# A change to a kernel

A Trainium2 kernel in raw Bass. Each change is traced through the code before it is run; then its result is given, and at the end why.

## The inputs

From the reference program:

~~~python
D_MODEL = 1024
BATCH = 1
SEQ = 1024
DEPTH = 1
GRID_W = 64
CTX_LEN = 256
D_RNN = D_MODEL
LRU_BLOCKS = 8
LRU_BLOCK_W = D_RNN // LRU_BLOCKS
LRU_CONV_W = 4
LRU_CONV_LEFT = 2
LRU_C = 8.0
NA_HEADS = 16
HEAD_DIM = 64
D_ATT = NA_HEADS * HEAD_DIM
NA_ROWS = 8
NA_COLS = 16
ROPE_BASE = 10000.0
D_FF = ((8 * D_MODEL // 3 + 127) // 128) * 128
FFN_CONV_W = 3
FFN_CONV_LEFT = 1
N_MOD = 6
EPS = 1e-6
NEG_INF = -1e30
IN_SPLITS = (D_RNN, D_RNN + D_ATT, D_RNN + 2 * D_ATT, 2 * D_RNN + 2 * D_ATT, 2 * D_RNN + 3 * D_ATT, 2 * D_RNN + 3 * D_ATT + D_MODEL)
IN_COLS = 2 * D_RNN + 3 * D_ATT + 2 * D_MODEL
CTX_KV_COLS = D_RNN + 2 * D_ATT
kernel_name = 'hybrid_rglru_natten_dit_block'
_drawn_inputs = setup_inputs
def setup_inputs(seed: int = 0) -> dict:
    key = jax.random.key(seed)
    ks = jax.random.split(key, 32)
    L = DEPTH
    def nrm(k, shape, scale):
        return jax.random.normal(k, shape, jnp.float32) * scale
    a0 = jax.random.uniform(ks[15], (L, 2, D_RNN), jnp.float32, 0.9, 0.999)
    return {
        'x': nrm(ks[0], (BATCH, SEQ, D_MODEL), 1.0),
        'c': nrm(ks[1], (BATCH, D_MODEL), 1.0),
        'ctx': nrm(ks[2], (BATCH, CTX_LEN, D_MODEL), 1.0),
        'c_ctx': nrm(ks[3], (D_MODEL,), 1.0),
        'w_mod': nrm(ks[4], (L, D_MODEL, N_MOD * D_MODEL), 0.5 * D_MODEL ** -0.5),
        'b_mod': nrm(ks[5], (L, N_MOD * D_MODEL), 0.02),
        'norm_mix_g': 1.0 + nrm(ks[6], (L, D_MODEL), 0.02),
        'norm_ffn_g': 1.0 + nrm(ks[7], (L, D_MODEL), 0.02),
        'w_in': nrm(ks[8], (L, D_MODEL, IN_COLS), D_MODEL ** -0.5),
        'lru_conv_w': nrm(ks[9], (L, LRU_CONV_W, D_RNN), LRU_CONV_W ** -0.5),
        'lru_conv_b': nrm(ks[10], (L, D_RNN), 0.02),
        'lru_wa': nrm(ks[11], (L, 2, LRU_BLOCKS, LRU_BLOCK_W, LRU_BLOCK_W), LRU_BLOCK_W ** -0.5),
        'lru_ba': nrm(ks[12], (L, 2, D_RNN), 0.02),
        'lru_wx': nrm(ks[13], (L, 2, LRU_BLOCKS, LRU_BLOCK_W, LRU_BLOCK_W), LRU_BLOCK_W ** -0.5),
        'lru_bx': nrm(ks[14], (L, 2, D_RNN), 0.02),
        'lru_lambda': jnp.log(a0) - jnp.log1p(-a0),
        'q_norm_g': 1.0 + nrm(ks[16], (L, HEAD_DIM), 0.02),
        'k_norm_g': 1.0 + nrm(ks[17], (L, HEAD_DIM), 0.02),
        'na_rpb': nrm(ks[18], (L, NA_HEADS, 2 * NA_ROWS - 1, 2 * NA_COLS - 1), 0.1),
        'w_rnn_out': nrm(ks[19], (L, D_RNN, D_MODEL), D_RNN ** -0.5),
        'w_na_out': nrm(ks[20], (L, D_ATT, D_MODEL), D_ATT ** -0.5),
        'w_out': nrm(ks[21], (L, D_MODEL, D_MODEL), D_MODEL ** -0.5),
        'w_up': nrm(ks[22], (L, D_MODEL, 2 * D_FF), D_MODEL ** -0.5),
        'ffn_conv_w': nrm(ks[23], (L, FFN_CONV_W, 2 * D_FF), FFN_CONV_W ** -0.5),
        'ffn_conv_b': nrm(ks[24], (L, 2 * D_FF), 0.02),
        'w_down': nrm(ks[25], (L, D_FF, D_MODEL), D_FF ** -0.5),
    }
def setup_inputs(seed=0):
    import zlib
    import numpy as np
    out = dict(_drawn_inputs(seed))
    spreads = {}
    factors = {'ctx': 4.167,
     'norm_mix_g': 8.0,
     'norm_ffn_g': 8.0,
     'lru_conv_b': 5.432,
     'lru_ba': 8.0,
     'lru_bx': 8.0,
     'q_norm_g': 8.0,
     'k_norm_g': 8.0,
     'na_rpb': 39.143,
     'ffn_conv_b': 8.0}
    for name, (base, spread) in spreads.items():
        noise = np.random.default_rng([zlib.crc32(name.encode()), seed]).standard_normal(out[name].shape)
        drawn = base * np.exp(spread * noise) if base else spread * noise
        out[name] = __import__('jax').numpy.asarray(drawn.astype(out[name].dtype))
    for name, factor in factors.items():
        out[name] = (out[name] * factor).astype(out[name].dtype)
    return out
~~~

## The kernel

This version passes the check below. Parts that the changes do not touch are left out, as marked.

~~~python
from contextlib import ExitStack
import numpy as np
import concourse.bass as bass
from concourse import mybir
F32 = mybir.dt.float32
F32R = mybir.dt.float32r
ALU = mybir.AluOpType
ACT = mybir.ActivationFunctionType
AX_X = mybir.AxisListType.X
P = 128
D = 1024
KC = D // P
T = 1024
C = 256
N = C + T
GW = 64
HD = 64
PAIRS = KC
# ... lines 19 to 22 left out
FC = FF // P
UP_UNITS = 2 * FC
EPS = 1e-6
NEG = -1e30
HALF = 512
# ... lines 28 to 32 left out
    last = None
    for k in range(chunks):
        pe.matmul(out, w_hi(k), x_hi(k), start=(k == 0), stop=False)
        pe.matmul(out, w_hi(k), x_lo(k), start=False, stop=False)
        last = pe.matmul(out, w_lo(k), x_hi(k), start=False, stop=(k == chunks - 1))
    return last
def build(nc, xT, ctxT, svec, c_rows, w_modk, w_shiftT, w_modT, b_mod, gains, w_fm, w_qkv, lru_w, lru_p, qk_g, rpb,
          w_mix, w_ff, w_down, ffn_p, consts, outT, yr_d, yn_d, smr_d, smn_d, x1_d, h_d, bias_d):
    with ExitStack() as top:
        def sem(name):
            return top.enter_context(nc.semaphore(name))
        def sbuf(stack, name, shape, dt=F32):
            return stack.enter_context(nc.sbuf_tensor(name, shape, dt))
        def psum(stack, name, shape):
            return stack.enter_context(nc.psum_tensor(name, shape, F32))
        mod = sbuf(top, "mod", [P, 6 * KC, 2])
        gain = sbuf(top, "gain", [P, 2, KC])
        bm = sbuf(top, "bm", [P, 6 * KC])
        ones = sbuf(top, "ones", [P, 1])
        ident = sbuf(top, "ident", [P, P])
        eps = sbuf(top, "eps", [P, 1])
        lrup = sbuf(top, "lrup", [P, 11, KC])
        decay = sbuf(top, "decay", [P, 2, 2, KC])
        raw = sbuf(top, "raw", [P, 3, 1024])
        wh = sbuf(top, "wh", [P, 2, KC, P], F32R)
        wl = sbuf(top, "wl", [P, 2, KC, P], F32R)
        weights = (raw, wh, wl, [sem(f"raw_in{s}") for s in range(3)], sem("w_hi"), sem("w_lo"))
        every = psum(top, "banks", [P, 8, HALF])
        banks = (every[:, 0:4, :].rearrange("p (a b) c -> p a (b c)", a=2),
                 every[:, 4:7, :].rearrange("p a c -> p (a c)"), every[:, 7, :])
# ... lines 63 to 68 left out
        setup_block(nc, sem, sbuf, xT, ctxT, svec, c_rows, w_modk, w_shiftT, gains, b_mod, lru_p, consts, w_fm, w_qkv,
                    mod, bm, gain, ones, ident, eps, lrup, decay, xnh, xnl, qh, ql, weights, banks)
        ab.close()
        mix_first = (sem("c_first_in"), sem("c_w_hi"), sem("c_w_lo"), sem("c_full"))
        ffn_first = ([sem(f"d_raw_in{s}") for s in range(4)], sem("d_w_hi"), sem("d_w_lo"))
        with ExitStack() as cd:
            yh = sbuf(cd, "yh", [P, KC, T], F32R)
            yl = sbuf(cd, "yl", [P, KC, T], F32R)
            with ExitStack() as rest:
                sbuf(rest, "rest_of_tokens", [P, 2 * KC * C])
                mixer_sync, mixer_pool, mixer_pe, mixer_act, mixer_dve, mixer_over = mixer_programs(
                    nc, sem, sbuf, w_fm, w_qkv, lru_w, qk_g, rpb, bias_d, consts, w_mix,
                    eps, lrup, decay, xnh, xnl, qh, ql, weights, banks, yh, yl, yr_d, yn_d, smr_d, smn_d, mix_first)
            with ExitStack() as stream:
                x1 = sbuf(stream, "x1", [P, KC, T])
                sc = sbuf(stream, "sc", [P, D])
                total = sbuf(stream, "total_x1", [P, T])
                merge_sync, merge_pool, merge_pe, merge_act, merge_dve, merge_over = merge_programs(
                    nc, sem, sbuf, xT, w_mix, w_ff, c_rows, w_modT, bm, mod, sc, total, x1, x1_d, yh, yl, yn_d, smr_d,
# ... lines 88 to 94 stand in the diff
                def _(sp):
                    mixer_sync(sp)
                    merge_sync(sp)
                    ffn_sync(sp)
# ... lines 99 to 118 left out
SEGS = ((0, C), (C, C + HALF), (C + HALF, N))
# ... lines 120 to 124 left out
def setup_block(nc, sem, sbuf, xT, ctxT, svec, c_rows, w_modk, w_shiftT, gains, b_mod, lru_p, consts, w_fm, w_qkv,
                mod, bm, gain, ones, ident, eps, lrup, decay, xnh, xnl, qh, ql, weights, banks):
    raw, wh, wl, raw_in, w_hi, w_lo = weights
    TB = N // P
    with ExitStack() as st:
# ... lines 130 to 132 left out
        total = sbuf(st, "total", [P, N])
# ... lines 134 to 138 left out
        gm = sbuf(st, "gm", [P, 2, KC])
        la = sbuf(st, "la", [P, 6, 2, KC])
        mrow = sbuf(st, "mrow", [P, 3, HALF])
        rms = sbuf(st, "rms", [P, 3, TB])
        power = sbuf(st, "power_a", [P, 1])
# ... lines 144 to 147 left out
        ss = gf[:, 0:TB]
        rs = lower[:, 0:N]
# ... lines 150 to 159 left out
        squared = sem("a_squared")
        summed = sem("a_summed")
        mean_done = sem("a_mean")
        mean_square = sem("a_mean_square")
        root_done = sem("a_root")
        rstd_done = sem("a_rstd")
        spread = sem("a_spread")
# ... lines 167 to 169 left out
        scaled = sem("a_scaled")
        hi_done = sem("a_hi")
        lo_done = sem("a_lo")
# ... lines 173 to 175 left out
        flat = lambda a, s: a[:, s, :, :].rearrange("p k c -> p (k c)")
# ... lines 177 to 402 left out
BIAS_ALL = 28
# ... lines 404 to 406 left out
def mixer_programs(nc, sem, sbuf, w_fm, w_qkv, lru_w, qk_g, rpb, bias_d, consts, w_mix,
                   eps, lrup, decay, xnh, xnl, qh, ql, weights, banks, yh, yl, yr_d, yn_d, smr_d, smn_d, mix_first):
    with ExitStack() as st:
        raw, fh, fl, raw_in, w_hi, w_lo = weights
# ... lines 411 to 424 left out
        warm = sbuf(att, "warm", [P, PAIRS])
# ... lines 426 to 448 left out
        bias = sbuf(st, "bias", [P, 2, BIAS_ALL, GW])
# ... lines 450 to 457 left out
        power = sbuf(st, "power", [P, 1])
# ... lines 459 to 462 left out
        ident = cst[:, 0:P]
# ... lines 464 to 467 left out
        S, lower, F_ps = banks
# ... lines 469 to 483 left out
        mean_square = sem("b_mean_square")
# ... lines 485 to 521 left out
        def split_count(u, i, last=False):
# ... lines 523 to 558 left out
        EXCHANGED = {0: 1, 1: 2, 4: 3}
# ... lines 560 to 574 left out
        def block_pair(buf, b0, b1):
            step = b1 - b0
# ... lines 577 to 674 left out
        def gpsimd(pool):
# ... lines 676 to 685 left out
            def exchange_low(i, job, sigmoids):
                src, dst, c0, n, _ = TR_JOBS[job]
                cols = slice(c0, c0 + n)
                done = 2 * EXCHANGED[job] - 2
# ... lines 690 to 709 left out
            def inverse_root(i, c):
                s0, s1 = CHUNKS[c]
                v = rstd[:, 0, s0:s1, :]
                pool.wait_ge(mean_square, i * 2 + c + 1)
                pool.tensor_tensor(rstd[:, 1, s0:s1, :], v, power[:, :].unsqueeze(1).broadcast_to(v.shape), ALU.pow)\
                    .then_inc(rms_root, 1)
# ... lines 716 to 754 left out
        def tensor(pe):
# ... lines 756 to 807 left out
            def scores(i, u):
# ... lines 809 to 820 left out
                k0 = KEY_ROW0[t] * GW
# ... lines 822 to 880 left out
            def mix_piece(k):
# ... lines 882 to 887 left out
                done = pe.matmul(F_ps, fl[:, 0, k, :], yh[:, k, 0:HALF], start=False, stop=(k == KC - 1))
                if k == KC - 1:
                    done.then_inc(mix_full, 1)
            def turn(i, first, last):
# ... lines 892 to 936 left out
                def piece():
# ... lines 938 to 943 left out
                    done = chunk(F_ps, MN, k, *SEGS[1 + j])
# ... lines 945 to 965 left out
        def scalar(act):
# ... lines 967 to 983 left out
            def gate_pieces(i, d, pieces):
                for n in pieces:
                    c0, c1 = SEGS[n % 3]
                    f_evac(i, gate_use(i, d, n), (gR, gI[d])[n // 3][:, c0:c1], ACT.Sigmoid,
                           bias=lp[:, 5 + 2 * (n // 3) + d:6 + 2 * (n // 3) + d])
# ... lines 989 to 997 left out
            def root(i, d):
                act.wait_ge(one_minus, i * 2 + d + 1)
                act.activation(gD[:, :], gD[:, :], ACT.Sqrt).then_inc(rooted, 1)
# ... lines 1001 to 1166 left out
        def vector(dve):
# ... lines 1168 to 1174 left out
            total = [0]
# ... lines 1176 to 1295 left out
            def mix_low(n):
                dve.wait_ge(mix_in, 16 * n + 16)
                dve.wait_ge(mix_hi, n + 1)
                flat = lambda a: a[:, n, :, :].rearrange("p k c -> p (k c)")
# ... lines 1300 to 1422 left out
def mod_column(dve, n, b, row, sc, dots, bm, mod, dotted, mod_done, count):
    dve.tensor_tensor_reduce(out=row, in0=row, in1=sc[:, :], scale=1.0, scalar=0.0, op0=ALU.mult, op1=ALU.add,
                             accum_out=dots[:, b:b + 1]).then_inc(dotted, 1)
    dve.wait_ge(dotted, count)
    dve.tensor_tensor(mod[:, bass.ds(n, 1), 0:1].rearrange("p a b -> p (a b)"), dots[:, b:b + 1],
                      bm[:, bass.ds(n, 1)], ALU.add).then_inc(mod_done, 1)
def merge_programs(nc, sem, sbuf, xT, w_mix, w_ff, c_rows, w_modT, bm, mod, sc, total, x1, x1_d, yh, yl, yn_d, smr_d,
                   smn_d, weights, every, mixer_over, mix_first, ffn_first):
    raw, wh, wl = weights[0:3]
    with ExitStack() as st:
        ah = [yh, sbuf(st, "na_h", [P, KC, T], F32R)]
        al = [yl, sbuf(st, "na_l", [P, KC, T], F32R)]
        aux = sbuf(st, "aux", [P, 2, T])
        ys = sbuf(st, "ys", [P, 2, T])
        row0 = sbuf(st, "row_c", [P, D])
        rows = (row0[:, :], raw[:, 2, :])
        dots = sbuf(st, "dots_c", [P, 2])
# ... lines 1440 to 1446 stand in the diff
        rows_in = [sem(f"c_rows_in{s}") for s in range(2)]
        dotted, mod_done = sem("c_dotted"), sem("c_mod_done")
        raw_in = [sem(f"c_raw_in{s}") for s in range(2)]
        aux_in = [sem(f"c_aux_in{s}") for s in range(2)]
        ys_in = [sem(f"c_ys_in{s}") for s in range(2)]
        y_hi, y_lo = sem("c_y_hi"), sem("c_y_lo")
# ... lines 1453 to 1462 stand in the diff
                sp.dma_start(raw[:, n % 2, :], w_mix[n]).then_inc(raw_in[n % 2], 16)
            sp.wait_ge(w_lo, 2)
            sp.dma_start(rows[1], w_modT[1]).then_inc(rows_in[1], 16)
# ... lines 1466 to 1470 left out
            sp.dma_start(sc[:, :], bass.AP(tensor=c_rows.tensor, offset=0, ap=[[0, P], [1, D]])).then_inc(c_in, 16)
            for n in range(2, units):
                if n >= 4:
                    sp.wait_ge(w_lo, n - 1)
                    sp.dma_start(raw[:, n % 2, :], w_mix[n]).then_inc(raw_in[n % 2], 16)
                for q in columns_of(n - 1):
                    sp.wait_ge(mod_done, q - 1)
                    sp.dma_start(rows[q % 2], w_modT[q]).then_inc(rows_in[q % 2], 16)
            for q in columns_of(units - 1):
                sp.wait_ge(mod_done, q - 1)
                sp.dma_start(rows[q % 2], w_modT[q]).then_inc(rows_in[q % 2], 16)
            for n in range(2):
                sp.wait_ge(w_lo, units - 1 + n)
                sp.dma_start(raw[:, n, :], w_ff[n]).then_inc(ffn_in[n], 16)
        def gpsimd(pool):
# ... lines 1486 to 1490 left out
            pool.memset(total[:, :], 0.0).then_inc(zeroed, 1)
            for n in range(2):
                pool.dma_start(aux[:, n, :], smr_d[n]).then_inc(aux_in[n], 16)
            for n in range(KC):
# ... lines 1495 to 1497 left out
                if n >= 2:
                    pool.wait_ge(free, 2 * n - 2)
                    pool.dma_start(aux[:, n % 2, :], smr_d[n]).then_inc(aux_in[n % 2], 16)
            for n in range(KC, units):
                src = (smr_d, smn_d, xT)[n // KC]
                pool.wait_ge(free, 2 * n - 2)
# ... lines 1504 to 1512 stand in the diff
                    pe.wait_ge(y_lo, KC)
                if ph == 2:
                    pe.wait_ge(merged_lo, 2 * KC - 2)
                s = ph % 2
                def block_pair(r):
                    for b in range(2):
                        n = r * 2 + (KC * ph + b)
                        pe.wait_ge(w_lo, n + 1)
                        if ph == 2 and r == 0 and b == 0:
                            pe.wait_ge(free, n * 2 - 2)
                            for k in range(KC):
                                if k == KC - 1:
                                    pe.wait_ge(merged_lo, 2 * KC)
                                for half in range(2):
                                    cols = slice(HALF * half, HALF * half + HALF)
                                    for w, y in ((wh, ah[s]), (wh, al[s]), (wl, ah[s])):
                                        last = pe.matmul(ps(half), w[:, b, k, :], y[:, k, cols],
                                                         start=(k == 0 and w is wh and y is ah[s]),
                                                         stop=(k == KC - 1 and w is wl))
                                    if k == KC - 1:
                                        last.then_inc(full, 1)
                            continue
                        for half in range(2):
                            if n == 0 and half == 0:
# ... lines 1537 to 1539 left out
                            if n >= 2:
                                pe.wait_ge(free, n * 2 + half - 3)
                            cols = slice(HALF * half, HALF * half + HALF)
                            three_passes(pe, ps(2 * b + half), lambda k: wh[:, b, k, :],
# ... lines 1544 to 1551 stand in the diff
                act.copy(flat(wh, b), raw[:, b, :]).then_inc(w_hi, 1)
            def y_split(n):
                act.wait_ge(ys_in[n % 2], (n // 2) * 16 + 16)
                act.copy(ah[1][:, n, :], ys[:, n % 2, :]).then_inc(y_hi, 1)
            act.wait_ge(full, 2)
# ... lines 1557 to 1560 left out
            for n in range(1, KC):
                y_split(n)
                act.wait_ge(full, 2 * n + 2)
                w_split(n + 2, n % 2)
            for r in range(KC // 2, units // 2 - 1):
# ... lines 1566 to 1575 stand in the diff
                dve.wait_ge(raw_in[b], (n // 2) * 16)
                dve.tensor_tensor(flat(wl, b), raw[:, b, :], flat(wh, b).bitcast(F32), ALU.subtract)\
                   .then_inc(w_lo, 1)
            def y_split(n):
                dve.wait_ge(y_hi, n + 1)
# ... lines 1581 to 1590 stand in the diff
                def column(q):
                    dve.wait_ge(rows_in[q % 2], q // 2 * 16 + 16)
                    mod_column(dve, q + 2 * KC, q % 2, rows[q % 2], sc, dots, bm, mod, dotted, mod_done, q + 1)
                def step(n, m, b, more):
                    dve.wait_ge(aux_in[b], (n - b) * 8 + 16)
                    for half in range(2):
                        cols = slice(HALF * half, HALF * half + HALF)
                        out = x1[:, bass.ds(m, 1), cols].rearrange("p a c -> p (a c)")
                        dve.wait_ge(full, n * 2 + half + 1)
                        if ph == 0:
                            dve.tensor_tensor(out, ps(2 * b + half), aux[:, b, cols], ALU.mult)\
                               .then_inc(free, 1)
                        elif ph == 1:
                            dve.tensor_tensor(aux[:, b, cols], ps(2 * b + half), aux[:, b, cols],
                                              ALU.mult).then_inc(part, 1)
                            dve.wait_ge(part, m * 2 + half + 1)
                            dve.tensor_tensor(out, out, aux[:, b, cols], ALU.add)\
                               .then_inc(free, 1)
                            dve.wait_ge(free, n * 2 + half + 1)
                        else:
                            dve.scalar_tensor_tensor(out, ps(2 * b + half),
                                                     mod[:, bass.ds(m + 2 * KC, 1), 0:1].rearrange("p a b -> p (a b)"),
                                                     aux[:, b, cols], ALU.mult, ALU.add).then_inc(free, 1)
                            dve.wait_ge(free, n * 2 + half + 1)
                            dve.tensor_tensor(square[:, :], out, out, ALU.mult).then_inc(squared, 1)
                            dve.wait_ge(squared, m * 2 + half + 1)
                            dve.tensor_tensor(total[:, cols], total[:, cols], square[:, :], ALU.add).then_inc(summed, 1)
                        for q in columns_of(n)[half:half + 1]:
                            column(q)
                    if more:
                        w_split(n + 2, b)
                    if ph == 1:
                        for half in range(2):
                            cols = slice(HALF * half, HALF * half + HALF)
                            out = x1[:, bass.ds(m, 1), cols]
                            dve.tensor_scalar(ah[0][:, bass.ds(m, 1), cols], out, 1.0, None, ALU.mult)\
                               .then_inc(merged_hi, 1)
                            dve.wait_ge(merged_hi, m * 2 + half + 1)
                            dve.tensor_tensor(al[0][:, bass.ds(m, 1), cols], out,
                                              ah[0][:, bass.ds(m, 1), cols].bitcast(F32), ALU.subtract)\
                               .then_inc(merged_lo, 1)
                if ph == 0:
                    for n in range(KC):
# ... lines 1634 to 1639 left out
                        step(n, n, n % 2, n > 0)
                        if n == 0:
                            y_split(0)
                else:
# ... lines 1644 to 1655 stand in the diff
DOWN = 2 * FC
DOWN_RING = 6
# ... lines 1658 to 1671 stand in the diff
        tl = sbuf(st, "tl_d", [P, 4, 4, HALF], F32R)
        conv = sbuf(st, "conv_d", [P, 2, T])
# ... lines 1674 to 1690 stand in the diff
        silu_done, gated, h_out = sem("d_silu"), sem("d_gated"), sem("d_h_out")
        tr_sum, tr_hi, tr_lo = sem("d_tr_sum"), sem("d_tr_hi"), sem("d_tr_lo")
        sums, op_hi, op_lo = sem("d_sums"), sem("d_op_hi"), sem("d_op_lo")
        product, taken, post = sem("d_product"), sem("d_taken"), sem("d_post")
        h_in = [sem(f"d_h_in{n}") for n in range(2)]
        down_hi, down_lo, chunk_used = sem("d_down_hi"), sem("d_down_lo"), sem("d_chunk_used")
        rest_in, full, out_done, stored = sem("d_rest_in"), sem("d_full"), sem("d_out_done"), sem("d_stored")
        raw_of = lambda n: raw3[:, :] if n % 4 == 3 else raw[:, n % 4, :]
        raw_at = lambda n: n // 4 * 16 + 16
        line = lambda a: a.rearrange("p k c -> p (k c)")
        flat = lambda a, s: line(a[:, s, :, :])
        tap = lambda j, b, k: fp[:, j, 4 * b + k:4 * b + k + 1]
        up_banks = lambda j: (wide(0), wide(2)) if j % 2 == 0 else (wide(4), wide(6))
# ... lines 1704 to 1707 left out
        def op_slot(q, g):
            if g == OP_S4:
                half = slice(4 * (q % 2), 4 * (q % 2) + 4)
# ... lines 1711 to 1727 left out
        def sync(sp):
            def load(n):
                src = w_ff[n] if n < UP_UNITS else w_down[(n - UP_UNITS) % FC]
                sp.dma_start(raw_of(n), src).then_inc(raw_in[n % 4], 16)
            def load_pair(j):
                p = j - 2
                for n in (2 * j, 2 * j + 1):
                    if 0 <= p < PLAIN:
                        sp.wait_ge(w_lo, n - 3)
# ... lines 1737 to 1739 left out
            def load_h(c):
# ... lines 1741 to 1743 left out
                sp.dma_start(sw[:, c % 2, :], h_d[k, :, HALF * p:HALF * p + HALF]).then_inc(h_in[c % 2], 16)
# ... lines 1745 to 1749 left out
            sp.wait_ge(merge_free, 6 * KC)
            sp.wait_ge(merge_mod, 4 * KC)
            load_pair(1)
            sp.dma_start(fp[:, :, :], ffn_p).then_inc(fp_in, 16)
            load_pair(2)
            for j in range(FC):
# ... lines 1756 to 1770 left out
                sp.dma_start(h_d[j], ca).then_inc(h_out, 16)
# ... lines 1772 to 1774 left out
            for c in range(4, DOWN):
                load_down(c)
                if c == 6:
                    for m in range(KC):
                        sp.dma_start(rest(m), x1_d[m, :, low]).then_inc(rest_in, 16)
                if c == FC + 4:
                    for m in range(KC):
                        sp.wait_ge(out_done, m + 1)
                        sp.dma_start(outT[m, :, low], rest(m)).then_inc(stored, 16)
                if c == FC + 12:
                    sp.wait_ge(stored, 16 * KC)
                    for m in range(KC):
                        sp.dma_start(rest(m), x1_d[m, :, high]).then_inc(rest_in, 16)
            for m in range(KC):
                sp.wait_ge(out_done, KC + m + 1)
                sp.dma_start(outT[m, :, high], rest(m)).then_inc(stored, 16)
            sp.wait_ge(stored, 32 * KC)
# ... lines 1792 to 1834 stand in the diff
                    if j >= 2:
                        pe.wait_ge(conved, 2 * (j - 2) + b + 1)
                    for cols in (low, high):
                        last = three_passes(pe, bank[:, cols], lambda k: wh[:, b, k, :], lambda k: wl[:, b, k, :],
                                            lambda k: xh[:, k, cols], lambda k: xl[:, k, cols], KC)
                    last.then_inc(used, 1)
            def times(q, n, x_hi, x_lo):
# ... lines 1842 to 1845 left out
                three_passes(pe, every[:, BANK[n], :], lambda k: hi[:, w0 + k, :], lambda k: lo[:, w0 + k, :], x_hi, x_lo, 4)\
                    .then_inc(product, 1)
            def tokens(k0, cols):
                return lambda k: xh[:, k0 + k, cols], lambda k: xl[:, k0 + k, cols]
# ... lines 1850 to 1881 left out
            for c in range(DOWN - DOWN_TAIL):
                pe.wait_ge(down_lo, 2 * c + 2)
                for m in range(KC):
# ... lines 1885 to 1891 left out
                    if c == FC - 1:
                        last.then_inc(full, 1)
                if c != FC - 1:
                    last.then_inc(chunk_used, 1)
            for m in range(KC):
# ... lines 1897 to 1899 left out
                    last = down(c, m)
                last.then_inc(full, 1)
        def scalar(act):
            def w_high(n):
# ... lines 1904 to 1912 stand in the diff
            def silu(j):
                act.wait_ge(conved, 2 * j + (1 if j < PLAIN else 2))
                act.activation(ca, ca, ACT.Silu).then_inc(silu_done, 1)
            def tr_high(step):
                for n in range(4):
                    act.wait_ge(tr_sum, 4 * step + n + 1)
                    src = tr_place(step, n)
                    if n == 1:
                        last = act.activation(th[:, 2, step, :], src, ACT.Identity, bias=shift_step[:, step:step + 1])
                    else:
                        last = act.copy(th[:, (0, 2, 1, 3)[n], step, :], src)
                    last.then_inc(tr_hi, 1)
            def op_high(q, g):
                d = 3 * q + g
                if g in (OP_RAW, OP_G):
                    unit = 2 * (q + PLAIN) + (g == OP_G)
                    act.wait_ge(raw_in[unit % 4], raw_at(unit))
# ... lines 1930 to 1942 left out
                act.copy(line(op_slot(q, g)[0]), op_source(q, g)).then_inc(op_hi, 1)
# ... lines 1944 to 1969 left out
            def down_high(c):
                w_hi_c = down_slot(c)[0]
                act.wait_ge(raw_in[(UP_UNITS + c) % 4], raw_at(UP_UNITS + c))
                if c < DOWN_RING:
                    act.wait_ge(product, DOWN_FREE[c])
                elif (c - DOWN_RING) % FC == FC - 1:
                    act.wait_ge(full, KC)
                else:
                    act.wait_ge(chunk_used, chunks_used(c - DOWN_RING))
                act.copy(line(w_hi_c), raw_of(UP_UNITS + c)).then_inc(down_hi, 1)
                act.wait_ge(h_in[c % 2], c // 2 * 16 + 16)
                if c >= 4:
                    if (c - 4) % FC == FC - 1:
                        act.wait_ge(full, KC)
                    else:
                        act.wait_ge(chunk_used, chunks_used(c - 4))
                act.copy(h_slot(xh, c), sw[:, c % 2, :]).then_inc(down_hi, 1)
# ... lines 1987 to 1995 left out
            for q in range(STRIPS):
# ... lines 1997 to 2011 left out
                act.copy(tt[:, 0, :], every[:, BANK[A11], :]).then_inc(taken, 1)
# ... lines 2013 to 2026 left out
        def vector(dve):
            def w_low(n):
                dve.wait_ge(w_hi, n + 1)
                dve.wait_ge(raw_in[n % 4], raw_at(n))
                dve.tensor_tensor(flat(wl, n % 2), raw_of(n), flat(wh, n % 2).bitcast(F32), ALU.subtract).then_inc(w_lo, 1)
            dve.wait_ge(merge_mod, 4 * KC)
            dve.scalar_tensor_tensor(gm[:, :], mod[:, 4 * KC:5 * KC, 0], 1.0, gain[:, 1, :], ALU.add, ALU.mult)\
               .then_inc(gm_done, 1)
# ... lines 2035 to 2062 stand in the diff
                dve.scalar_tensor_tensor(out[:, 1:T], src[:, 0:T - 1], tap(j, b, 0), out[:, 1:T], ALU.mult, ALU.add)\
                   .then_inc(conv_step, 1)
            def conv_right(j, b, src, count):
                out = (ca, cg)[b]
                dve.wait_ge(conv_step, count)
                dve.scalar_tensor_tensor(out[:, 0:T - 1], src[:, 1:T], tap(j, b, 2), out[:, 0:T - 1], ALU.mult, ALU.add)\
                   .then_inc(conved, 1)
            def tr_sums(step):
# ... lines 2071 to 2077 stand in the diff
                dve.scalar_tensor_tensor(q1, q1, q_shift, p0, ALU.add, ALU.subtract).then_inc(tr_sum, 1)
                dve.wait_ge(tr_sum, 4 * step + 3)
                dve.scalar_tensor_tensor(q0, q0, q_shift, q1, ALU.add, ALU.subtract).then_inc(tr_sum, 1)
            def tr_lows(step):
                for n in range(4):
                    dve.wait_ge(tr_hi, 4 * step + n + 1)
                    dve.wait_ge(tr_sum, 4 * step + n + 1)
                    t = (0, 2, 1, 3)[n]
                    hi = th[:, t, step, :].bitcast(F32)
                    if n == 1:
                        last = dve.scalar_tensor_tensor(tl[:, t, step, :], tr_place(step, n), shift_step[:, step:step + 1], hi,
                                                        ALU.add, ALU.subtract)
                    else:
                        last = dve.tensor_tensor(tl[:, t, step, :], tr_place(step, n), hi, ALU.subtract)
                    last.then_inc(tr_lo, 1)
            def op_sum(q, n):
                unit = 2 * (q + PLAIN)
                a, g = raw_of(unit), raw_of(unit + 1)
                if n == S1:
                    dve.wait_ge(raw_in[unit % 4], raw_at(unit))
                    dve.wait_ge(raw_in[(unit + 1) % 4], raw_at(unit + 1))
# ... lines 2099 to 2109 left out
            def op_low(q, g):
# ... lines 2111 to 2114 left out
                dve.tensor_tensor(line(lo), op_source(q, g), line(hi).bitcast(F32), ALU.subtract).then_inc(op_lo, 1)
# ... lines 2116 to 2174 left out
            def sum_conv(j, b):
                src, count = (full_a, full_g)[b], 2 * j + 2 - b
# ... lines 2177 to 2246 left out
def kernel(**inputs):
# ... lines 2248 to 2251 left out
    cols = lambda v: v.reshape(-1, P).T
# ... lines 2253 to 2277 left out
    aps = {k: nc.dram_tensor(k, v.shape, mybir.dt.from_np(v.dtype), kind="ExternalInput").ap()
           for k, v in arrays.items()}
    aps["outT"] = nc.dram_tensor("outT", (KC, P, T), F32, kind="ExternalOutput").ap()
    aps["h_d"] = nc.dram_tensor("h_d", (FC, P, T), F32, kind="Internal").ap()
    for k in ("yr_d", "yn_d", "smr_d", "smn_d", "x1_d"):
        aps[k] = nc.dram_tensor(k, (KC, P, T), F32, kind="Internal").ap()
    aps["bias_d"] = nc.dram_tensor("bias_d", (GW, 2 * PAIRS, 16, GW), F32, kind="Internal").ap()
# ... lines 2285 to 2288 left out
~~~

## The check

Each version is built for the chip and then run in the instruction-level simulator with its race detector on. The run must end, and the outputs must be finite and agree with the reference within bounds. A version can fail by a data race, a semaphore race, a deadlock, NaN or inf, wrong values, a read of memory that it has not written, or a refusal by the build. The simulator fills memory that was never written with NaN and refuses most reads of bytes that still belong to an earlier tile.

## Change 1, to the kernel above

~~~diff
--- before.py
+++ after.py
@@ -88,7 +88,7 @@
                     smn_d, weights, every, mixer_over, mix_first, ffn_first)
             ops = sbuf(cd, "operands", [P, 4, 2, KC, P], F32R)
             ffn_sync, ffn_pool, ffn_pe, ffn_act, ffn_dve = ffn_programs(
-                nc, sem, sbuf, w_ff, w_down, ffn_p, mod, total, gain, ones, ident, x1, ops, yh, yl, outT, x1_d, h_d,
+                nc, sem, sbuf, w_ff, w_down, ffn_p, mod, total, gain, ones, ident, eps, x1, ops, yh, yl, outT, x1_d, h_d,
                 weights, every, merge_over, ffn_first)
             with nc.Block() as block:
                 @block.sync
@@ -1440,7 +1440,7 @@
         square = sbuf(st, "square_c", [P, HALF])
         yr_out, stage_out, yn_out, yr_lo, scores_read = mixer_over
         _, w_hi, w_lo, full = mix_first
-        ffn_in, ffn_hi, ffn_lo = ffn_first
+        ffn_in = ffn_first[0]
         squared, zeroed = sem("c_squared"), sem("c_zeroed")
         ps = lambda n: every[:, (7, 0, 1, 2)[n], :]
         c_in, c_silu = sem("c_c_in"), sem("c_c_silu")
@@ -1453,10 +1453,34 @@
         free, summed = sem("c_free"), sem("c_summed")
         part = sem("c_part")
         merged_hi, merged_lo = sem("c_merged_hi"), sem("c_merged_lo")
-        x1_out = sem("c_x1_out")
+        x1_out, x1_high_out = sem("c_x1_out"), sem("c_x1_high_out")
         units = 3 * KC
-        columns_of = lambda n: (2 * n, 2 * n + 1) if n < KC else (n + KC,)
+        columns_of = lambda n: (2 * n, 2 * n + 1) if n <= KC else (n + KC + 1,) if n < units - 1 else ()
         flat = lambda a, s: a[:, s, :, :].rearrange("p k c -> p (k c)")
+        last_bank = lambda b, half: every[:, ((7, 0), (1, 7))[b][half], :]
+        last_count = lambda b, half: 2 * units - 3 + 2 * half + b
+        def last_unit(pe, b, half, k0, k1):
+            n, cols, out = units - 2 + b, slice(HALF * half, HALF * half + HALF), last_bank(b, half)
+            if k0 == 0:
+                pe.wait_ge(w_lo, n + 1)
+                pe.wait_ge(free, 2 * units - 3 if (b, half) == (1, 1) else 2 * n + half - 3)
+            for k in range(k0, k1):
+                pe.matmul(out, wh[:, b, k, :], yh[:, k, cols], start=(k == 0), stop=False)
+                pe.matmul(out, wh[:, b, k, :], yl[:, k, cols], start=False, stop=False)
+                last = pe.matmul(out, wl[:, b, k, :], yh[:, k, cols], start=False, stop=(k == KC - 1))
+            if k1 == KC:
+                last.then_inc(full, 1)
+        def last_step(dve, b, half):
+            n, m, cols = units - 2 + b, KC - 2 + b, slice(HALF * half, HALF * half + HALF)
+            out, count = x1[:, m, cols], last_count(b, half)
+            dve.wait_ge(aux_in[b], (n - b) * 8 + 16)
+            dve.wait_ge(full, count)
+            dve.scalar_tensor_tensor(out, last_bank(b, half), mod[:, m + 2 * KC, 0:1], aux[:, b, cols], ALU.mult, ALU.add)\
+               .then_inc(free, 1)
+            dve.wait_ge(free, count)
+            dve.tensor_tensor(square[:, :], out, out, ALU.mult).then_inc(squared, 1)
+            dve.wait_ge(squared, count - 4 * KC)
+            dve.tensor_tensor(total[:, cols], total[:, cols], square[:, :], ALU.add).then_inc(summed, 1)
         def sync(sp):
             for n in range(2, 4):
                 sp.wait_ge(yr_lo, KC + n - 3)
@@ -1504,9 +1528,11 @@
                 pool.dma_start(aux[:, n % 2, :], src[n % KC]).then_inc(aux_in[n % 2], 16)
                 if n >= 2 * KC + 2:
                     pool.dma_start(x1_d[n - 2 * KC - 2], x1[:, n - 2 * KC - 2, :]).then_inc(x1_out, 16)
-            for m in range(KC - 2, KC):
-                pool.wait_ge(free, 2 * (2 * KC + m) + 2)
-                pool.dma_start(x1_d[m], x1[:, m, :]).then_inc(x1_out, 16)
+            for half, done in ((0, x1_out), (1, x1_high_out)):
+                cols = slice(HALF * half, HALF * half + HALF)
+                for b in range(2):
+                    pool.wait_ge(free, last_count(b, half))
+                    pool.dma_start(x1_d[KC - 2 + b, :, cols], x1[:, KC - 2 + b, cols]).then_inc(done, 16)
         def tensor(pe):
             for ph in range(3):
                 if ph == 1:
@@ -1544,8 +1570,10 @@
                                          lambda k: wl[:, b, k, :], lambda k: ah[s][:, k, cols],
                                          lambda k: al[s][:, k, cols], KC).then_inc(full, 1)
                 block_pair(0)
-                for r in range(1, KC // 2):
+                for r in range(1, KC // 2 - (ph == 2)):
                     block_pair(r)
+            for b in range(2):
+                last_unit(pe, b, 0, 0, KC)
         def scalar(act):
             def w_split(n, b):
                 act.wait_ge(raw_in[b], (n // 2) * 16)
@@ -1566,10 +1594,6 @@
                 for b in range(2):
                     act.wait_ge(full, r * 4 + (2 * b + 2))
                     w_split(r * 2 + (b + 2), b)
-            for n in range(2):
-                act.wait_ge(full, 2 * units + 2 * n - 2)
-                act.wait_ge(ffn_in[n], 16)
-                act.copy(flat(wh, n), raw[:, n, :]).then_inc(ffn_hi, 1)
         def vector(dve):
             def w_split(n, b):
                 dve.wait_ge(w_hi, n + 1)
@@ -1581,10 +1605,6 @@
                 dve.wait_ge(ys_in[n % 2], (n // 2) * 16 + 16)
                 dve.tensor_tensor(al[1][:, n, :], ys[:, n % 2, :],
                                   ah[1][:, n, :].bitcast(F32), ALU.subtract).then_inc(y_lo, 1)
-            def ffn_split(n):
-                dve.wait_ge(ffn_in[n], 16)
-                dve.wait_ge(ffn_hi, n + 1)
-                dve.tensor_tensor(flat(wl, n), raw[:, n, :], flat(wh, n).bitcast(F32), ALU.subtract).then_inc(ffn_lo, 1)
             for ph in range(3):
                 if ph == 2:
                     dve.wait_ge(mod_done, KC)
@@ -1644,12 +1664,12 @@
                     for r in range(0, KC // 2 - (ph == 2)):
                         for b in range(2):
                             step(r * 2 + (KC * ph + b), r * 2 + b, b, True)
-                if ph == 2:
-                    for b in range(2):
-                        step(units - 2 + b, KC - 2 + b, b, False)
-                        if b == 0:
-                            ffn_split(0)
-        return sync, gpsimd, tensor, scalar, vector, (free, mod_done, summed, x1_out)
+            last_step(dve, 0, 0)
+            for q in columns_of(units - 2):
+                column(q)
+            last_step(dve, 1, 0)
+        return sync, gpsimd, tensor, scalar, vector, (free, mod_done, full, summed, x1_out, x1_high_out, last_unit,
+                                                      last_step, last_count)
 PLAIN = 3
 STRIPS = FC - PLAIN
 DOUBLES = 5
@@ -1658,14 +1678,13 @@
 DOWN_TAIL = 4
 ORDER_NORM = (0, 4, 1, 5, 2, 6, 3, 7)
 OUT_BANK = (5, 4, 6, 7, 2, 0, 1, 3)
-def ffn_programs(nc, sem, sbuf, w_ff, w_down, ffn_p, mod, total, gain, ones, ident, x1, ops, xh, xl, outT, x1_d, h_d,
-                 weights, every, merge_over, ffn_first):
+def ffn_programs(nc, sem, sbuf, w_ff, w_down, ffn_p, mod, total, gain, ones, ident, eps, x1, ops, xh, xl, outT, x1_d,
+                 h_d, weights, every, merge_over, ffn_first):
     with ExitStack() as st:
         fp = sbuf(st, "fp", [P, FC, 8])
         gm = sbuf(st, "gm_d", [P, KC])
         shift_step = sbuf(st, "shift_step", [P, 4])
         rms = sbuf(st, "rms_d", [P, 3, KC])
-        power = sbuf(st, "power_d", [P, 1])
         full_c = sbuf(st, "full_c", [P, 2, T])
         raw3 = sbuf(st, "raw3_d", [P, 1024])
         th = sbuf(st, "th_d", [P, 4, 4, HALF], F32R)
@@ -1674,17 +1693,21 @@
         tt = sbuf(st, "tt_d", [P, 2, HALF])
         sw = sbuf(st, "sw_d", [P, 2, HALF])
         raw, wh, wl = weights[0:3]
-        merge_free, merge_mod, summed, x1_out = merge_over
+        merge_free, merge_mod, merge_full, summed, x1_out, x1_high_out, last_unit, last_step, last_count = merge_over
         raw_in, w_hi, w_lo = ffn_first
         full_a, full_g = full_c[:, 0, :], full_c[:, 1, :]
         ca, cg = conv[:, 0, :], conv[:, 1, :]
         s1, s2 = sw[:, 0, :], sw[:, 1, :]
         wide = lambda b: every[:, b:b + 2, :].rearrange("p a c -> p (a c)")
-        rs = wide(4)
+        rs = every[:, 4:6, :]
         ss = every[:, 6, 0:KC]
+        warm = every[:, 6, KC:KC + 1]
         low, high = slice(0, HALF), slice(HALF, T)
-        power_set, norm_chain = sem("d_power"), sem("d_norm_chain")
-        MEAN, MEAN_SQUARE, ROOT, NEWTON_1, NEWTON_2, RSTD, SPREAD = range(1, 8)
+        HALVES = (low, high)
+        half_of = lambda a, h: a[:, KC // 2 * h:KC // 2 * h + KC // 2]
+        norm_chain = sem("d_norm_chain")
+        MEAN, MEAN_SQUARE, ROOT, INVERSE, NEWTON_1, NEWTON_2, RSTD, SPREAD = range(1, 9)
+        norm_count = lambda h, step: SPREAD * h + step
         fp_in = sem("d_fp_in")
         gm_done, scaled, hi_done, lo_done = sem("d_gm"), sem("d_scaled"), sem("d_hi"), sem("d_lo")
         used, centre, conv_step, conved = sem("d_used"), sem("d_centre"), sem("d_conv_step"), sem("d_conved")
@@ -1792,43 +1815,53 @@
         def gpsimd(pool):
             pool.wait_ge(merge_free, 6 * KC)
             pool.wait_ge(merge_mod, 4 * KC)
-            pool.memset(power[:, :], -0.5).then_inc(power_set, 1)
-            pool.wait_ge(power_set, 1)
-            pool.wait_ge(norm_chain, MEAN_SQUARE)
-            pool.tensor_tensor(rms[:, 1, :], rms[:, 0, :], power[:, :].broadcast_to([P, KC]), ALU.pow)\
-                .then_inc(norm_chain, 1)
             for j in range(FC):
                 pool.wait_ge(conved, 2 * j + 2)
                 pool.wait_ge(silu_done, j + 1)
                 pool.tensor_tensor(ca, ca, cg, ALU.mult).then_inc(gated, 1)
         def tensor(pe):
-            pe.wait_ge(summed, 2 * KC)
-            for b in range(KC):
-                last = pe.matmul(ss[:, b:b + 1], total[:, P * b:P * b + P], ones[:, 0:1], start=True, stop=True)
-            last.then_inc(norm_chain, 1)
-            pe.wait_ge(norm_chain, RSTD)
-            for b in range(KC):
-                last = pe.transpose(rs[:, P * b:P * b + P], rms[:, 1, b:b + 1].broadcast_to([P, P]), ident[:, :])
-            last.then_inc(norm_chain, 1)
-            def first_pair(i, b):
-                k = ORDER_NORM[i]
-                pe.wait_ge(lo_done, i + 1)
-                for half in range(2):
-                    cols = slice(HALF * half, HALF * half + HALF)
-                    out = up_banks(0)[b][:, cols]
-                    pe.matmul(out, wh[:, b, k, :], xh[:, k, cols], start=(i == 0), stop=False)
-                    pe.matmul(out, wh[:, b, k, :], xl[:, k, cols], start=False, stop=False)
-                    last = pe.matmul(out, wl[:, b, k, :], xh[:, k, cols], start=False, stop=(i == KC - 1))
-                if i == KC - 1:
+            def sum_squares(h):
+                pe.wait_ge(summed, 2 * KC - 2 + 2 * h)
+                for b in range(KC // 2 * h, KC // 2 * h + KC // 2):
+                    last = pe.matmul(ss[:, b:b + 1], total[:, P * b:P * b + P], ones[:, 0:1], start=True, stop=True)
+                last.then_inc(norm_chain, 1)
+            def spread(h):
+                pe.wait_ge(norm_chain, norm_count(h, RSTD))
+                for b in range(KC // 2):
+                    c = KC // 2 * h + b
+                    last = pe.transpose(rs[:, h, P * b:P * b + P], rms[:, 1, c:c + 1].broadcast_to([P, P]), ident[:, :])
+                last.then_inc(norm_chain, 1)
+            def first_pair(h, i, b):
+                k, cols = ORDER_NORM[i], HALVES[h]
+                pe.wait_ge(w_lo, b + 1)
+                pe.wait_ge(lo_done, KC * h + i + 1)
+                out = up_banks(0)[b][:, cols]
+                pe.matmul(out, wh[:, b, k, :], xh[:, k, cols], start=(i == 0), stop=False)
+                pe.matmul(out, wh[:, b, k, :], xl[:, k, cols], start=False, stop=False)
+                last = pe.matmul(out, wl[:, b, k, :], xh[:, k, cols], start=False, stop=(i == KC - 1))
+                if h == 1 and i == KC - 1:
                     last.then_inc(used, 1)
-            pe.wait_ge(w_lo, 2)
+            last_unit(pe, 0, 1, 0, KC // 2)
+            sum_squares(0)
+            last_unit(pe, 0, 1, KC // 2, KC)
+            spread(0)
+            last_unit(pe, 1, 1, 0, KC)
+            for b in range(2):
+                for i in range(2):
+                    first_pair(0, i, b)
+            for i in range(2, KC):
+                for b in range(2):
+                    first_pair(0, i, b)
+                if i == 3:
+                    sum_squares(1)
+                if i == 5:
+                    spread(1)
             for i in range(5):
-                first_pair(i, 0)
-                first_pair(i, 1)
-            for i in range(5, KC):
-                first_pair(i, 0)
-            for i in range(5, KC):
-                first_pair(i, 1)
+                for b in range(2):
+                    first_pair(1, i, b)
+            for b in range(2):
+                for i in range(5, KC):
+                    first_pair(1, i, b)
             for j in range(1, PLAIN):
                 for b, bank in enumerate(up_banks(j)):
                     pe.wait_ge(w_lo, 2 * j + b + 1)
@@ -1904,9 +1937,28 @@
                 act.wait_ge(raw_in[n % 4], raw_at(n))
                 act.wait_ge(used, n - 1)
                 act.copy(flat(wh, n % 2), raw_of(n)).then_inc(w_hi, 1)
-            for i, k in enumerate(ORDER_NORM):
-                act.wait_ge(scaled, i + 1)
-                act.activation(xh[:, k, :], x1[:, k, :], ACT.Identity, bias=mod[:, 3 * KC + k, 0:1]).then_inc(hi_done, 1)
+            def first_high(n):
+                act.wait_ge(merge_full, last_count(n, 1))
+                act.wait_ge(raw_in[n], 16)
+                act.copy(flat(wh, n), raw_of(n)).then_inc(w_hi, 1)
+            def root(h):
+                act.wait_ge(norm_chain, norm_count(h, MEAN_SQUARE))
+                act.activation(half_of(rms[:, 2, :], h), half_of(rms[:, 0, :], h), ACT.Sqrt).then_inc(norm_chain, 1)
+            def high_half(h, i):
+                k, cols = ORDER_NORM[i], HALVES[h]
+                act.wait_ge(scaled, KC * h + i + 1)
+                act.activation(xh[:, k, cols], x1[:, k, cols], ACT.Identity, bias=mod[:, 3 * KC + k, 0:1]).then_inc(hi_done, 1)
+            act.activation(warm, eps[:, :], ACT.Sqrt)
+            root(0)
+            first_high(0)
+            for i in range(KC):
+                high_half(0, i)
+                if i == 1:
+                    first_high(1)
+                if i == 5:
+                    root(1)
+            for i in range(KC):
+                high_half(1, i)
             act.wait_ge(fp_in, 16)
             def centres(j, b, src):
                 act.activation((ca, cg)[b], src, ACT.Identity, bias=tap(j, b, 3), scale=tap(j, b, 1)).then_inc(centre, 1)
@@ -2035,28 +2087,61 @@
             dve.tensor_tensor(shift_step[:, :], mod[:, 3 * KC + 4:4 * KC, 0], mod[:, 3 * KC:3 * KC + 4, 0], ALU.subtract)\
                .then_inc(gm_done, 1)
             dve.wait_ge(gm_done, 2)
-            v, r, w = (rms[:, n, :] for n in range(3))
-            dve.wait_ge(norm_chain, MEAN)
-            dve.tensor_scalar(v, ss, 1.0 / D, EPS, ALU.mult, ALU.add).then_inc(norm_chain, 1)
+            def mean_square(h):
+                dve.wait_ge(norm_chain, norm_count(h, MEAN))
+                dve.tensor_scalar(half_of(rms[:, 0, :], h), half_of(ss, h), 1.0 / D, EPS, ALU.mult, ALU.add)\
+                   .then_inc(norm_chain, 1)
+            def inverse_root(h):
+                v, r, w = (half_of(rms[:, n, :], h) for n in range(3))
+                dve.wait_ge(norm_chain, norm_count(h, ROOT))
+                dve.reciprocal(r, w).then_inc(norm_chain, 1)
+                dve.wait_ge(norm_chain, norm_count(h, INVERSE))
+                dve.tensor_tensor(w, v, r, ALU.mult).then_inc(norm_chain, 1)
+                dve.wait_ge(norm_chain, norm_count(h, NEWTON_1))
+                dve.scalar_tensor_tensor(w, w, -0.5, r, ALU.mult, ALU.mult).then_inc(norm_chain, 1)
+                dve.wait_ge(norm_chain, norm_count(h, NEWTON_2))
+                dve.scalar_tensor_tensor(r, w, 1.5, r, ALU.add, ALU.mult).then_inc(norm_chain, 1)
+            def scale_half(h, i):
+                k, cols = ORDER_NORM[i], HALVES[h]
+                if i == 0:
+                    dve.wait_ge(norm_chain, norm_count(h, SPREAD))
+                    dve.wait_ge((x1_out, x1_high_out)[h], (KC, 2)[h] * 16)
+                dve.scalar_tensor_tensor(x1[:, k, cols], x1[:, k, cols], gm[:, k:k + 1], rs[:, h, :], ALU.mult, ALU.mult)\
+                   .then_inc(scaled, 1)
+            def low_half(h, i):
+                k, cols = ORDER_NORM[i], HALVES[h]
+                dve.wait_ge(hi_done, KC * h + i + 1)
+                dve.scalar_tensor_tensor(xl[:, k, cols], x1[:, k, cols], mod[:, 3 * KC + k, 0:1],
+                                         xh[:, k, cols].bitcast(F32), ALU.add, ALU.subtract).then_inc(lo_done, 1)
+            mean_square(0)
+            inverse_root(0)
+            last_step(dve, 0, 1)
+            w_low(0)
+            scale_half(0, 0)
+            scale_half(0, 1)
+            low_half(0, 0)
+            scale_half(0, 2)
+            low_half(0, 1)
             w_low(1)
-            dve.wait_ge(norm_chain, ROOT)
-            dve.tensor_tensor(w, v, r, ALU.mult).then_inc(norm_chain, 1)
-            dve.wait_ge(norm_chain, NEWTON_1)
-            dve.scalar_tensor_tensor(w, w, -0.5, r, ALU.mult, ALU.mult).then_inc(norm_chain, 1)
-            dve.wait_ge(norm_chain, NEWTON_2)
-            dve.scalar_tensor_tensor(r, w, 1.5, r, ALU.add, ALU.mult).then_inc(norm_chain, 1)
-            dve.wait_ge(norm_chain, SPREAD)
-            dve.wait_ge(x1_out, 16 * KC)
-            for i in range(KC + 1):
-                if i < KC:
-                    k = ORDER_NORM[i]
-                    dve.scalar_tensor_tensor(x1[:, k, :], x1[:, k, :], gm[:, k:k + 1], rs, ALU.mult, ALU.mult)\
-                       .then_inc(scaled, 1)
-                if i >= 1:
-                    k = ORDER_NORM[i - 1]
-                    dve.wait_ge(hi_done, i)
-                    dve.scalar_tensor_tensor(xl[:, k, :], x1[:, k, :], mod[:, 3 * KC + k, 0:1],
-                                             xh[:, k, :].bitcast(F32), ALU.add, ALU.subtract).then_inc(lo_done, 1)
+            scale_half(0, 3)
+            low_half(0, 2)
+            scale_half(0, 4)
+            low_half(0, 3)
+            last_step(dve, 1, 1)
+            scale_half(0, 5)
+            low_half(0, 4)
+            mean_square(1)
+            scale_half(0, 6)
+            low_half(0, 5)
+            inverse_root(1)
+            scale_half(0, 7)
+            low_half(0, 6)
+            scale_half(1, 0)
+            low_half(0, 7)
+            for i in range(1, KC):
+                scale_half(1, i)
+                low_half(1, i - 1)
+            low_half(1, KC - 1)
             dve.wait_ge(fp_in, 16)
             def conv_left(j, b, src):
                 out = (ca, cg)[b]
@@ -2071,7 +2156,7 @@
                 p0, p1 = x1[:, step, low], x1[:, step, high]
                 q0, q1 = x1[:, 4 + step, low], x1[:, 4 + step, high]
                 q_shift = mod[:, 3 * KC + 4 + step, 0:1]
-                dve.wait_ge(lo_done, KC)
+                dve.wait_ge(lo_done, 2 * KC)
                 dve.tensor_tensor(p0, p1, p0, ALU.subtract).then_inc(tr_sum, 1)
                 dve.tensor_tensor(p1, q1, p1, ALU.subtract).then_inc(tr_sum, 1)
                 dve.wait_ge(tr_sum, 4 * step + 1)
~~~

### Trace

Step 1. The hunks, in order.
- build: passes `eps` to the FFN.
- merge names: `ffn_in = ffn_first[0]`; `x1_high_out` is new; `columns_of` is renumbered. `last_bank`, `last_count`, `last_unit`, `last_step` are added (banks 7, 0, 1, 7).
- merge pool: x1 rows 6 and 7 are stored by halves.
- merge PE, ACT, DVE: units 22 and 23 leave the loops, low halves run first, and the FFN weight split moves out.
- FFN: `power_d` is gone; `rs` is banks 4 and 5, `ss` bank 6 columns 0-7, `warm` bank 6 column 8. `norm_chain` has 8 steps per half.
- FFN engines: the norm runs by halves, Pool's pow becomes ACT Sqrt plus DVE reciprocal, and `tr_sums` waits for `2 * KC`.

Step 2. `columns_of`. Units 0..8 give q=0..17, units 9..22 give n+9 = 18..31, and unit 23 gives none: 32 columns, matching `merge_mod, 4 * KC`. Sync at n=9 loads 16 and 17 on mod_done 15 and 16, reached at step 7. At n=23 it loads q=31 on mod_done 30, reached when q=29 ends at step 20. Step 8 takes `[half:half+1]`, so 16 then 17. q=31 runs explicitly after `last_step(dve, 0, 0)`. The gates use q=0..7, covered by `dve.wait_ge(mod_done, KC)`. Counts agree.

Step 3. Counts of the last units. Units 0..21 leave full=44 and free=44. `last_count` gives (0,0)=45, (1,0)=46, (0,1)=47, (1,1)=48, and PE and DVE both use that order. Squared waits are 13..16 after 12 earlier increments. `merge_free, 6 * KC` = 48 is still reached.

Step 4. Are the banks free? (0,0) writes bank 7, last holding unit 20 half 0: free 41, and the wait is 2*22-3=41. (1,0) writes bank 1, unit 21 half 0: 43 and 43. (0,1) writes bank 0, unit 20 half 1: 42 and 42. (1,1) writes bank 7 again, after (0,0): the special wait is 45. All four match.

Step 5. Operands under the split. `last_unit` at half 1 reads high columns of `yh`/`yl` while the FFN may write `xh`/`xl`, the same buffers. Low writes touch other columns, and follow spread(0), which PE issues after both low units. The first high write waits for scaled 9, after `last_step(dve, 1, 1)` waited full 48.

Step 6. Weights. `first_high(0)` waits full 47, the last read of wh slot 0; `first_high(1)` waits 48. `w_low` follows through w_hi, so wl is covered too. The raw loads come after merge w_lo 23 and 24. PE now has `pe.wait_ge(w_lo, b + 1)` in each `first_pair`.

Step 7. Overlaid SBUF. `ops` and the FFN buffers are allocated after the stream stack closes, so `gm`, `shift_step` and `rms` fall on bytes of `sc`, while `last_step` still needs `aux`, `square` and `total`. `sc` is read last by column 31, and the FFN's DVE begins at merge_mod 32. By the printed sizes `aux` starts about 106 KB above the start of x1 and `square` about 127 KB; these lie under `tl`, `conv` and `sw`. `full_c` covers `total`. The conv writes follow `fp_in`, loaded only after free 48; `raw3` follows that too and lies on the finished `na_h`. The early writers are therefore only the three small tiles. `power_d` leaving only shrinks the space.

Step 8. x1 stores. Pool issues rows 0..5 (96), then two low halves at free 45 and 46 (128 = 16*KC), then two high halves, 32 on the other semaphore. `scale_half(0, 0)` waits for 128, `scale_half(1, 0)` for 32; both are full totals, so shared in-flight increments cannot satisfy them early. High halves of rows 0..5 are inside the 128.

Step 9. norm_chain. Half 0: sum 1, mean square 2, root 3, reciprocal 4, product 5, -0.5 step 6, r 7, spread 8. Half 1 runs 9..16, and PE issues sum_squares(1) after spread(0). The arithmetic r(1.5 - 0.5 v r²) with r=1/sqrt(v) is a proper Newton step. sum_squares(0) waits summed 14 = 12 + the two low steps, so total's low half is complete.

Step 10. Does the interleaving lock? DVE mean_square(0) needs PE's sum, issued after four chunks of (0,1) that need only free 42. DVE last_step(0,1) needs full 47, before spread(0). w_low(1) needs ACT's first_high(1): full 48, and PE gets there with free 45. mean_square(1) needs sum_squares(1), after i=3, so lo_done 4; DVE has issued low_half(0,3) and last_step(1,1). inverse_root(1) needs ACT root(1), after high_half(0,5); scale_half(0,5) is earlier. scale_half(1,0) needs spread(1), after i=5, lo_done 6, given by low_half(0,5) earlier. No cycle.

Step 11. first_pair banks: low uses 0 and 2, high 1 and 3. Bank 0's reader last_step(0,1) waits free 47 before any lo_done; bank 2's last reader is free 44; bank 1's is free 46. Each group is alone in its bank, with start at i=0. `used` rises only at h=1, b=0 then b=1. For j=1 banks 4..7 follow lo_done 16, hence all reads of rs, ss and bank 7.

Step 12. New operands. `warm` is fp32 [P,1], written by ACT from `eps`: legal. `scale_half` has one PSUM tensor input. Repeated adds to low `total` on DVE are separated by waits on later DVE instructions (free 46, squared 14), so the earlier add is finished.

Step 13. `warm` against bank 6. ACT issues it right after split 23, with no increment. PE's sum_squares(0) writes columns 0..3 of that bank, and DVE reads them, with no semaphore from warm. The Trainium skill's PSUM page says two engines in one bank and quadrant at the same time collide, even at different columns. Bytes are disjoint (column 8). In time, PE's write comes after unit 23's low half, which itself needs w_lo 24 from the split just before warm, and after its evacuation: 24 matmuls of 512 columns plus DVE work, against one [P,1] activation. An overlap would require ACT to stall there, perhaps on a table load of about 1.3 µs plus drain. Those 24 matmuls take about 5 µs warm. From sum_squares(1) on, root(0) in ACT's strict FIFO orders it.

Step 14. The buffers, counts and wait cycles close. The riskiest new access is `act.activation(warm, eps[:, :], ACT.Sqrt)` in bank 6. No byte overlaps, and its distance in time rests on `pe.wait_ge(summed, 2 * KC - 2 + 2 * h)`, though a strictly bank-wise ordering check could object. The forecast is a pass, with a data race on bank 6 as the main alternative.

Verdict before the run: it passes the check (chance of passing: 75 in 100).

### Result

The version failed with a data race.

~~~text
PsumBankConflict: PSUM bank conflict (core 0): PE WRITE(banks) and the earlier Activation WRITE(banks) both use PSUM bank 6, partitions 0-31, and nothing orders them: the earlier instruction is Activation instruction #1139 and engine PE is only synchronized with Activation instructions through #1138.
Prior Instruction I-16186 : ACT Activation out=[dt.float32@banks_set+3080:[[4096, 128], [1, 1]]] in=[dt.float32@eps_set:[[1, 128], [1, 1]], 0, 1, 0] func=ActivationFunctionType.Sqrt 
Current Instruction I-10489 :  PE Matmult wait:S[c_summed]>=14 out=[dt.float32@banks_set+3072:[[4096, 128], [1, 1]]] in=[dt.float32@ones_set:[[1, 128], [1, 1]], dt.float32@total_x1_set:[[1024, 128], [1, 128]]] start_tensor_calc=True stop_tensor_calc=True tile_size=(128, 128) tile_position=(0, 0) 
~~~

## Trying a fix

Step 13 found this unordered pair and excused it by distance in time. Activation #1139 is the `warm` write, byte 3080; PE's write at 3072 is `sum_squares(0)`, whose `c_summed` wait of 14 covers ACT only through #1138. PE needs a counted completion of `warm`.

~~~diff
--- before.py
+++ after.py
@@ -1707,6 +1707,6 @@
         half_of = lambda a, h: a[:, KC // 2 * h:KC // 2 * h + KC // 2]
         norm_chain = sem("d_norm_chain")
-        MEAN, MEAN_SQUARE, ROOT, INVERSE, NEWTON_1, NEWTON_2, RSTD, SPREAD = range(1, 9)
-        norm_count = lambda h, step: SPREAD * h + step
+        WARM, MEAN, MEAN_SQUARE, ROOT, INVERSE, NEWTON_1, NEWTON_2, RSTD, SPREAD = range(1, 10)
+        norm_count = lambda h, step: (SPREAD - WARM) * h + step
         fp_in = sem("d_fp_in")
         gm_done, scaled, hi_done, lo_done = sem("d_gm"), sem("d_scaled"), sem("d_hi"), sem("d_lo")
@@ -1822,4 +1822,5 @@
         def tensor(pe):
             def sum_squares(h):
+                pe.wait_ge(norm_chain, norm_count(h, WARM))
                 pe.wait_ge(summed, 2 * KC - 2 + 2 * h)
                 for b in range(KC // 2 * h, KC // 2 * h + KC // 2):
@@ -1949,5 +1950,5 @@
                 act.wait_ge(scaled, KC * h + i + 1)
                 act.activation(xh[:, k, cols], x1[:, k, cols], ACT.Identity, bias=mod[:, 3 * KC + k, 0:1]).then_inc(hi_done, 1)
-            act.activation(warm, eps[:, :], ACT.Sqrt)
+            act.activation(warm, eps[:, :], ACT.Sqrt).then_inc(norm_chain, 1)
             root(0)
             first_high(0)
~~~

`warm` now makes `norm_chain` 1, and PE waits for it before touching bank 6. Half 0 counts 2 to 9, half 1 counts 10 to 17; `sum_squares(1)` waits for 9, which PE's own `spread(0)` gives. ACT needs nothing from PE after split 23 to issue `warm`, so no cycle arises. No semaphore or space is added. A left-out wait on `norm_chain`, or a second fault in later banks or overlaid SBUF, remains the risk. Chance of passing: 84 in 100.

The patched version passed the check.

The pass confirms that counting `warm` on `norm_chain` ends the report; the patched version was not run on a chip. It cures the fault. The "byte 3080" of the cause is element 3080, and 3072 too counts fp32 elements. At h=1 the new wait orders nothing more, as `lo_done` already follows `spread(0)`. PE can no longer overlap `sum_squares(0)` with `warm`. A separate semaphore would also serve, without the renumbering.

## Why change 1 failed

The rule comes from the message and from the Trainium skill's PSUM page: two engines in one bank and quadrant at once collide, even at disjoint columns, with error 1004 and possibly lost writes. So this is a chip rule too. At least 36 matmuls stand in PE's stream between the wait for split 23 and the second write, so real overlap seems unlikely. Before the change, the printed norm code had no ACT warm-up in bank 6.

The trace in hindsight. Step 13 reached the exact pair and wrote that there is "no semaphore from warm", then let elapsed time close it: "about 5 µs warm" of matmuls against one activation. Time is not an order. The check needs a chain of increments and waits, and `root(0)`, the next ACT step that signals, comes after `sum_squares(0)`. The patched version supplies the chain.



Step 14 erred in resting on `pe.wait_ge(summed, 2 * KC - 2 + 2 * h)`. That count comes from DVE, whose last word from ACT predates the warm-up. It then ranked the certain objection as a mere alternative. Of `warm`, step 12 checked only that it is a legal operand.

To carry over. When any access to PSUM is added, such as a dummy activation that loads a table early, find the accesses by other engines before and after it to that bank in a shared quadrant, whatever the column. Require for each pair a semaphore chain that starts at the earlier access, or at a later compute instruction or drain on its own engine, and reaches the later one. An estimate of elapsed time does not close the question.
